# A change to a kernel

A Trainium2 kernel in raw Bass. Each change is traced through the code before it is run; then its result is given, and at the end why.

## The inputs

From the reference program:

~~~python
D_MODEL = 1024
BATCH = 1
SEQ = 256
DEPTH = 2
N_BRANCH = 4
MIX_W = D_MODEL // N_BRANCH
HEAD_DIM = 64
CONV_A_K = 31
NA_HEADS = MIX_W // HEAD_DIM
NA_ROWS = 8
NA_COLS = 16
GRID_W = 64
DIL_HEADS = MIX_W // HEAD_DIM
DIL_PAIRS = ((128, 1), (512, 4), (2048, 16))
SWA_Q_HEADS = MIX_W // HEAD_DIM
SWA_KV_HEADS = SWA_Q_HEADS // 2
SWA_WINDOW = 128
Q_BLOCK = 128
ROPE_THETA = 500000.0
ROPE_DIMS = HEAD_DIM // 4
D_FF = 2816
FFN_CONV_K = 3
EPS = 1e-6
NEG_INF = -1e30
IN_SIZES = (
    N_BRANCH * D_MODEL,
    2 * MIX_W,
    3 * NA_HEADS * HEAD_DIM,
    3 * DIL_HEADS * HEAD_DIM,
    SWA_Q_HEADS * HEAD_DIM,
    2 * SWA_KV_HEADS * HEAD_DIM,
)
N_IN = sum(IN_SIZES)
IN_SPLITS = [int(s) for s in np.cumsum(IN_SIZES)[:-1]]
DEPTH_2 = 1
CHUNK = 128
SSD_INNER = D_MODEL
SSD_HEADDIM = 64
SSD_HEADS = SSD_INNER // SSD_HEADDIM
SSD_GROUPS = 2
SSD_STATE = 128
SSD_CONV = 4
SSD_CONV_DIM = SSD_INNER + 2 * SSD_GROUPS * SSD_STATE
LRU_WIDTH = D_MODEL
LRU_BLOCKS = 4
def setup_inputs(seed=0):
    out = dict(first_inputs(seed))
    for name, value in second_inputs(seed + 1).items():
        if name != "x":
            out[name + "_2"] = value
    return out
def setup_inputs(seed=0):
    import zlib
    import numpy as np
    out = dict(_drawn_inputs(seed))
    spreads = {}
    factors = {'g_mix': 3.23,
     'gate_b': 8.0,
     'a_conv_b': 4.246,
     'a_ln_g': 3.628,
     'a_ln_b': 8.0,
     'na_qn': 8.0,
     'na_kn': 8.0,
     'na_rpb': 3.077,
     'dil_qn': 8.0,
     'dil_kn': 8.0,
     'swa_qn': 8.0,
     'swa_kn': 8.0,
     'swa_sink': 8.0,
     'ffn_conv_b': 4.457,
     'norm_mix_2': 3.556,
     'ssd_conv_b_2': 5.661,
     'ssd_norm_2': 29.068,
     'lru_conv_b_2': 8.386,
     'lru_b_a_2': 35.22,
     'lru_b_i_2': 50.322,
     'norm_ffn_2': 14.743,
     'ffn_conv_b_2': 21.062,
     'norm_final_2': 23.243,
     'ssd_d_2': 64.0}
    for name, (base, spread) in spreads.items():
        noise = np.random.default_rng([zlib.crc32(name.encode()), seed]).standard_normal(out[name].shape)
        drawn = base * np.exp(spread * noise) if base else spread * noise
        out[name] = __import__('jax').numpy.asarray(drawn.astype(out[name].dtype))
    for name, factor in factors.items():
        out[name] = (out[name] * factor).astype(out[name].dtype)
    return out
~~~

## The kernel

This version passes the check below. Parts that the changes do not touch are left out, as marked.

~~~python
from contextlib import ExitStack, contextmanager
import numpy as np
import concourse.bass as bass
from concourse import mybir
F32 = mybir.dt.float32
F32R = mybir.dt.float32r
ALU = mybir.AluOpType
ACT = mybir.ActivationFunctionType
AX = mybir.AxisListType.X
P = 128
T = 256
D = 1024
CH = D // P
DEPTH = 2
EPS = 1e-6
# ... lines 16 to 28 stand in the diff
UNITS1 = 4 + QKT + VT + 4 * CH + 2 * CH + 3 * FF1
UNITS_BEFORE = 4 + QKT + VT
PAD1 = -UNITS1 % RING
# ... lines 32 to 35 left out
BRANCH_ORDER = [*BRANCH_AT[:LAG + 1]] + [k for c in range(CH - LAG - 1) for k in (OUT_AT[c], BRANCH_AT[c + LAG + 1])] + [*OUT_AT[CH - LAG - 1:]]
PIECES = [
# ... lines 38 to 40 left out
def columns(widths):
    at, out = 0, {}
    for name, w in widths:
        out[name] = at
# ... lines 45 to 51 stand in the diff
FF2 = 3072 // P
RET_PARTS = [(), (), (0, 1), (2, 3), (4,), (5,), (6,), (7,)]
UNITS2 = CH + SSD_T + 1 + 4 + CH + CH + CH + CH + CH + 3 * 2 * CH + CH + 3 * FF2
W15 = T + T // 2
P2, NP2 = columns([("g_mix", CH), ("g_ffn", CH), ("g_out", CH), ("ssd_conv", 5 * SSD_T), ("dt_bias", 1), ("a_log", 1),
                   ("ssd_d", CH), ("ssd_g", CH), ("lru_conv", 5 * CH), ("b_a", CH), ("b_i", CH), ("lam", CH),
                   ("ffn", 4 * FF2)])
K2, NK2 = columns([("perm", P), ("cos", T), ("sin", T), ("causal", W15), ("decay", RET_H * W15),
# ... lines 60 to 67 stand in the diff
        self.eng, self.name, self.per_trip, self.found = eng, name, per_trip, found
        self.n, self.loops, self.n_loops, self.last = {}, [], 0, None
    def value(self, sem, role, back=0):
        v = self.n.get((sem.name, role), 0) - back
        for reg, loop in self.loops:
            per = self.per_trip.get((loop, sem.name, role), 0)
            if per:
                v = reg * per + v
        return v
    def skip(self, sem, k=1, role="wait"):
        self.n[(sem.name, role)] = self.n.get((sem.name, role), 0) + k * STEP.get(sem.name, 1)
    def next(self, sem, k=1, role="wait"):
        self.skip(sem, k, role)
        return self.value(sem, role)
    def inc(self, sem, k=1):
        self.skip(sem, k, "made")
        self.last = sem
        return k * STEP.get(sem.name, 1)
    def made(self, sem, back=0):
        return self.value(sem, "made", back)
# ... lines 88 to 91 left out
        before = dict(self.n)
# ... lines 93 to 100 left out
def program(nc, t, per_trip, found, blocks=3):
    with ExitStack() as ctx:
        def sb(name, n, dt=F32):
            return ctx.enter_context(nc.sbuf_tensor(name, [P, n], dt))
        def signal(name, step=1):
            sem = ctx.enter_context(nc.semaphore(name))
            STEP[sem.name] = step
            return sem
        raw = [sb(f"raw{s}", D) for s in range(RING)]
        w_hi = [sb(f"w_hi{s}", D, F32R) for s in range(RING)]
        w_lo = [sb(f"w_lo{s}", D, F32R) for s in range(RING)]
        both = sb("both", 2 * CH * T, F32R)
        h_hi, h_lo = (both, 0), (both, 1)
        y_hi, y_lo = sb("y_hi", 2 * CH * T, F32R), sb("y_lo", 2 * CH * T, F32R)
        f_hi, f_lo = sb("f_hi", 2 * T, F32R), sb("f_lo", 2 * T, F32R)
        zero = sb("zero", T, F32R)
        x = sb("x", 2 * D)
# ... lines 118 to 124 stand in the diff
        A2R, _ = columns([("v", 2 * D), ("y", CH * T), ("p", 2 * W15)])
        arena = sb("arena", max(NA1, NA2))
        rows, rstd = sb("rows", T), sb("rstd", T)
        small = sb("small", 64)
        pre = sb("pre", 4 * T)
        mixf = sb("mixf", 2 * T)
        prm = sb("prm", max(NP1, NP2))
        psum = ctx.enter_context(nc.psum_tensor("psum", [P, 8 * 512], F32))
        def a1(name, lo, n):
            return arena[:, A1[name] + lo:A1[name] + lo + n]
        def a2(name, lo, n, parts=P, table=A2):
            lo = lo + table[name]
            return arena[0:parts, lo:lo + n] if isinstance(lo, int) else arena[0:parts, bass.ds(lo, n)]
        def ar(name, lo, n, parts=P):
            return a2(name, lo, n, parts, A2R)
        def c2(name, lo, n, parts=P):
            return a2("consts", K2[name] + lo, n, parts)
        def p2(name, lo=0, n=1, parts=P):
            lo = lo + P2[name]
            return prm[0:parts, lo:lo + n] if isinstance(lo, int) else prm[0:parts, bass.ds(lo, n)]
        def seg(h):
# ... lines 146 to 151 stand in the diff
            return buf[:, half * D + lo:half * D + lo + n]
        def slot(s):
            return bank(4 + s, 0, T)
        def turned_chunk(c, lo=0, n=T):
# ... lines 156 to 163 left out
        ident, ones, ones256 = (common[:, K0[n]:K0[n] + P] for n in ("ident", "ones", "ones256"))
        def part_of(buf, c, lo, n):
            whole, part = buf
            return whole[:, (2 * c + part) * T + lo:(2 * c + part) * T + lo + n]
        def chunk(buf, c, n=1):
# ... lines 169 to 173 left out
        unit_done = signal("unit_done")
        slot_free = signal("slot_free")
        act_free = signal("act_free")
        x_in = [signal(f"x_in{q}", 16) for q in range(4)]
        loaded, consts1_full = signal("loaded", 16), signal("consts1_full", 16)
        params_full = signal("params_full", 16)
        bias_full = signal("bias_full", 16)
        init = signal("init")
        vec, act_own = signal("vec"), signal("act_own")
        gate_done = signal("gate_done")
        acc_done = signal("acc_done")
        x_ready, sq_ready, stat_ready = signal("x_ready"), signal("sq_ready"), signal("stat_ready")
        turned_in, diag_ready, part_ready, turned = (signal(n) for n in ("turned_in", "diag_ready", "part_ready", "turned"))
# ... lines 187 to 194 stand in the diff
        yhi_ready, ylo_ready = signal("yhi_ready"), signal("ylo_ready")
        mixf_ready = signal("mixf_ready")
        fhi_ready, flo_ready = signal("fhi_ready"), signal("flo_ready")
# ... lines 198 to 221 left out
        def _(sp):
# ... lines 223 to 227 left out
            for s in range(RING):
                sp.dma_start(raw[s][:, :], t["units"][s]).then_inc(raw_full[s], d.inc(raw_full[s]))
            def load(index, s):
                sp.wait_ge(hi_ready, d.next(hi_ready))
                sp.wait_ge(lo_ready, d.next(lo_ready))
                unit = t["units"][index] if isinstance(index, int) else t["units"][bass.ds(index, 1)].rearrange("a p c -> p (a c)")
# ... lines 234 to 281 left out
        def _(act):
            d = Desk(act, "act", per_trip, found)
            units_hi = [0]
            def high(n=1):
                for _ in range(n):
                    if not d.loops and d.n.get((hi_ready.name, "made"), 0) >= total_units:
                        return
                    s = units_hi[0] % RING
                    units_hi[0] += 1
                    act.wait_ge(raw_full[s], d.next(raw_full[s]))
                    act.wait_ge(unit_done, d.next(unit_done, 1, "slot"))
                    act.activation(w_hi[s][:, :], raw[s][:, :], ACT.Copy).then_inc(hi_ready, d.inc(hi_ready))
# ... lines 294 to 322 left out
            def copy_low(k):
                src, dst = low_part(k)
                act.activation(dst, src, ACT.Copy).then_inc(low_out, d.inc(low_out))
            def exps(p, h):
# ... lines 327 to 329 left out
                for r in range(2):
                    last = act.activation(bank(h, r * T, T), bank(h, r * T, T), ACT.Exp,
                                          bias=small[:, c + 2 + r:c + 3 + r], accum_out=small[:, c + 4 + r:c + 5 + r])
                if q_tile >= SWA_TILE:
                    head = q_tile - SWA_TILE + 2 * h
                    last = act.activation(small[:, c + 6:c + 8], small[:, c + 2:c + 4], ACT.Exp,
                                          bias=prm[:, P1["sink"] + head:P1["sink"] + head + 1])
                last.then_inc(exp_ready, d.inc(exp_ready))
            def turned_scores(h):
                act.wait_ge(pt_ready, d.next(pt_ready))
                act.activation(a1("pts", h * 512, 512), bank(2), ACT.Copy).then_inc(pts_ready, d.inc(pts_ready))
            def y_high(p):
                act.wait_ge(o_ready, d.next(o_ready))
                act.activation(chunk(y_hi, PIECES[p][4]), bank(3, T, T), ACT.Copy).then_inc(yhi_ready, d.inc(yhi_ready))
            d.skip(unit_done, RING)
            act.wait_ge(init, d.next(init))
            for layer in range(DEPTH):
                def load_params1():
                    act.dma_start(prm[:, :], t["params1"][layer])\
                        .then_inc(params_full, d.inc(params_full))
                    if layer == 0:
                        high()
# ... lines 352 to 361 stand in the diff
                for k in range(2):
# ... lines 363 to 396 stand in the diff
                    gate_tiles[0] += 1
# ... lines 398 to 406 stand in the diff
                    if p == LN_AT + 1:
                        act.wait_ge(hf_ready, d.next(hf_ready))
                        act.activation(a1("sg", 0, 2 * T), a1("conv", 0, 2 * T), ACT.Square).then_inc(sq_ready, d.inc(sq_ready))
                    if p == LN_AT + 2:
                        act.wait_ge(var_ready, d.next(var_ready))
                        act.activation(rows[:, :], bank(3, 0, T), ACT.Copy).then_inc(var_out, d.inc(var_out))
                    if not more:
                        act.activation(rows[:, :], rows[:, :], ACT.Sqrt, bias=small[:, 60:61]).then_inc(sd_ready, d.inc(sd_ready))
# ... lines 415 to 425 left out
                    else:
                        for k in range(2):
                            act.wait_ge(hf_ready, d.next(hf_ready))
                            act.activation(a1("sg", k * T, T), a1("conv", k * T, T), ACT.Silu,
                                           bias=prm[:, P1["ln_b"] + k:P1["ln_b"] + k + 1]).then_inc(act_own, d.inc(act_own))
                        act.wait_ge(d.last, d.made(d.last))
                        act.activation(chunk(y_hi, 0, 2), a1("sg", 0, 2 * T), ACT.Copy).then_inc(yhi_ready, d.inc(yhi_ready))
# ... lines 433 to 483 left out
            def next_slot():
                slots[0] += 1
                return (slots[0] - 1) % RING
# ... lines 487 to 692 left out
        def _(pe):
            d = Desk(pe, "pe", per_trip, found)
            n_units, n_slots = [0], [0]
            def next_slot():
                s = n_slots[0] % RING
                n_slots[0] += 1
                return s
            def mm3(out, hi, lo, r_hi, r_lo, start, stop, **kw):
                pe.matmul(out, hi, r_hi, start=start, stop=False, **kw)
                pe.matmul(out, lo, r_hi, start=False, stop=False, **kw)
                return pe.matmul(out, hi, r_lo, start=False, stop=stop, **kw)
            def blocks_of(w, k):
                return w[:, k * P:(k + 1) * P]
            def unit():
                s = n_units[0] % RING
                n_units[0] += 1
                pe.wait_ge(lo_ready, d.next(lo_ready))
                return s
            def linear_unit(src_hi, src_lo, first=None, free=slot_free):
                s = unit()
                o = slot(next_slot())
                if free is not None:
                    pe.wait_ge(free, d.next(free))
                for c in range(CH):
                    if first is not None:
                        pe.wait_ge(first, d.next(first))
                    last = mm3(o, blocks_of(w_hi[s], c), blocks_of(w_lo[s], c), chunk(src_hi, c), chunk(src_lo, c),
                               c == 0, c == CH - 1)
                last.then_inc(unit_done, d.inc(unit_done))
            def up_unit(first=None):
                s = unit()
                k = next_slot()
                pe.wait_ge(slot_free, d.next(slot_free))
# ... lines 726 to 732 left out
            def value_part(part):
                s = unit()
                if part == 0:
                    pe.wait_ge(slot_free, d.next(slot_free, 2))
                    pair[:] = [next_slot(), next_slot()]
                for half in range(2):
                    for c in range(CH // 2):
                        at = part * (CH // 2) + c, half * P, P
                        last = mm3(slot(pair[half]), part_of(h_hi, *at), part_of(h_lo, *at),
# ... lines 742 to 757 stand in the diff
                    last = mm3(bank(2 * half + g), hi[:, at:at + P], lo[:, at:at + P],
                               w_hi[s][:, g * 512:(g + 1) * 512], w_lo[s][:, g * 512:(g + 1) * 512],
# ... lines 760 to 782 left out
            def turn_norm():
                pe.wait_ge(slot_free, d.value(slot_free, "wait", -RING))
# ... lines 785 to 792 left out
            def scores(p):
                q_tile, k_tile = PIECES[p][:2]
                for h in range(2):
                    lo, hi = h * HD, (h + 1) * HD
                    for r in range(2):
                        at = A1["qk"] + q_tile * T + r * P
                        ak = A1["qk"] + k_tile * T
                        last = pe.matmul(bank(h, r * T, T), arena[lo:hi, at:at + P], arena[lo:hi, ak:ak + T],
                                         start=True, stop=True)
                    last.then_inc(s_ready, d.inc(s_ready))
# ... lines 803 to 844 left out
            for layer in range(DEPTH):
                turn_norm()
# ... lines 847 to 902 stand in the diff
                    turn_scores(p, 1)
                    if more:
                        scores(p + 1)
                    fill()
# ... lines 907 to 919 left out
                    if p in (LN_AT, LN_AT + 1):
                        pe.wait_ge(yhi_ready, d.value(yhi_ready, "wait", -1))
                        pe.wait_ge(ylo_ready, d.value(ylo_ready, "wait", -1))
# ... lines 923 to 1153 left out
        def _(dve):
# ... lines 1155 to 1224 left out
                        dve.tensor_scalar(small[:, c + 2:c + 4], small[:, c:c + 2], prm[:, P1["sink"] + head:P1["sink"] + head + 1], -1.0, ALU.max, ALU.mult)\
# ... lines 1226 to 1228 left out
            def weights(p, h):
# ... lines 1230 to 1235 left out
                dve.reciprocal(small[:, c + 4:c + 6], small[:, c + 4:c + 6]).then_inc(vec, d.inc(vec))
                dve.wait_ge(d.last, d.made(d.last))
                dve.tensor_tensor(a1("sc", (2 * (p % 2) + h) * 512, 512).rearrange("p (r k) -> p r k", r=2), bank(h).rearrange("p (r k) -> p r k", r=2),
                                  small[:, c + 4:c + 6].to_broadcast([P, 2, T]), ALU.mult).then_inc(sc_ready, d.inc(sc_ready))
# ... lines 1240 to 1245 left out
            dve.memset(a1("u", 0, 2 * (T + TAPS - 1)), 0.0).then_inc(vec, d.inc(vec))
            dve.memset(small[:, 60:61], EPS).then_inc(init, d.inc(init))
            dve.sem_inc(slot_free, RING)
# ... lines 1249 to 1258 left out
            for layer in range(DEPTH):
                norm(P1["g_mix"], new_params=True)
                for k in range(2):
                    dve.wait_ge(sg_ready, d.next(sg_ready))
                    lo = k * (T + TAPS - 1) + TAPS // 2
                    dve.tensor_tensor(a1("u", lo, T), slot(k), a1("sg", k * T, T), ALU.mult)\
                        .then_inc(slot_free if k else vec, d.inc(slot_free if k else vec, RING if k else 1))
                dve.wait_ge(slot_free, d.made(slot_free))
                d.skip(unit_done, RING + QKT + VT + 4 * CH)
                taps = iter(range(TAPS))
                def conv_taps(n):
                    for _ in range(n):
# ... lines 1271 to 1306 stand in the diff
                conv_taps(3)
                weights(0, 1)
                conv_taps(TAPS)
                for p in range(len(PIECES)):
                    if p + 1 < len(PIECES):
                        softmax_scores(p + 1)
                    else:
                        dve.wait_ge(sd_ready, d.next(sd_ready))
                        dve.reciprocal(rstd[:, :], rows[:, :]).then_inc(vec, d.inc(vec))
# ... lines 1316 to 1328 left out
                    if p == LN_AT:
                        dve.wait_ge(mean_ready, d.next(mean_ready))
# ... lines 1331 to 1337 stand in the diff
                    gat = a1("gates", c * 4 * T, 4 * T)
                    part = a1("sc", b * 512, 512)
                    dve.wait_ge(unit_done, d.next(unit_done))
                    dve.scalar_tensor_tensor(part, gat[:, 0:512], 1.0, one, ALU.add, ALU.mult).then_inc(vec, d.inc(vec))
                    dve.scalar_tensor_tensor(two, gat[:, 512:1024], 1.0, two, ALU.add, ALU.mult).then_inc(vec, d.inc(vec))
                    dve.wait_ge(d.last, d.made(d.last))
                    dve.tensor_tensor(part[:, T:2 * T], two[:, T:2 * T], part[:, T:2 * T], ALU.add).then_inc(vec, d.inc(vec))
                    dve.tensor_tensor(two[:, 0:T], two[:, 0:T], part[:, 0:T], ALU.add).then_inc(vec, d.inc(vec))
                    dve.wait_ge(d.last, d.made(d.last))
                    dve.tensor_tensor(two[:, 0:T], two[:, 0:T], part[:, T:2 * T], ALU.add).then_inc(mixf_ready, d.inc(mixf_ready))
# ... lines 1348 to 1351 left out
                    dve.sem_inc(slot_free, d.inc(slot_free, 2))
# ... lines 1353 to 1360 left out
                def ffn(j, b):
                    at = (lambda k, o: prm[:, bass.ds(j * 8 + (P1["ffn"] + 4 * k + o), 1)])
                    buf = [pre[:, (2 * b + k) * T:(2 * b + k + 1) * T] for k in range(2)]
# ... lines 1364 to 1392 left out
            def next_slot():
                slots[0] += 1
                return (slots[0] - 1) % RING
# ... lines 1396 to 1488 left out
                dve.tensor_copy(a2("qk", b * T, T), slot(s)).then_inc(slot_free, d.inc(slot_free))
# ... lines 1490 to 1497 left out
                dve.tensor_copy(a2("qk", (RING + q) * T, T), slot(s)).then_inc(slot_free, d.inc(slot_free))
# ... lines 1499 to 1565 left out
                dve.tensor_tensor(a2("qk", c * T, T), a2("qk", c * T, T), c2("cos", 0, T), ALU.mult)\
                    .then_inc(vec, d.inc(vec))
                dve.tensor_tensor(tmp, bank(1 + c % 3, 0, T), c2("sin", 0, T), ALU.mult)\
                    .then_inc(vec, d.inc(vec))
                dve.wait_ge(d.last, d.made(d.last))
                dve.tensor_tensor(a2("qk", c * T, T), a2("qk", c * T, T), tmp, ALU.add)\
# ... lines 1572 to 1636 left out
                shifted_taps(chunk(pre, b), s, "ffn", j, 4, 3, cg_ready)
# ... lines 1638 to 1659 left out
def constants():
    q = np.arange(T)
    common = np.zeros((P, NK0), np.float32)
    common[:, K0["ident"]:K0["ident"] + P] = np.eye(P)
    common[:, K0["ones"]:K0["ones"] + P] = 1.0 / D
# ... lines 1665 to 1686 stand in the diff
    swa = np.where(np.abs(diff) <= 128, 0.0, NEG)
    for name, m in (("dil", dil), ("swa", swa)):
        k1[:, K1[name]:K1[name] + 2 * T] = m.reshape(2, P, T).transpose(1, 0, 2).reshape(P, 2 * T)
    return common, k1
def cols(w, order):
    w = w[:, order]
    return w.reshape(CH, P, -1, P).transpose(2, 1, 0, 3).reshape(-1, P, D)
# ... lines 1694 to 1699 stand in the diff
    return v.reshape(-1, P).T
def interleave(*parts):
    return np.stack(parts, 1).reshape(-1, *parts[0].shape[1:])
# ... lines 1703 to 1709 left out
def block1_layout(a):
    units, params, bias = [], [], []
# ... lines 1712 to 1717 left out
    swa_heads = np.concatenate([np.arange(64) + 64 * h for h in (0, 2, 1, 3)])
    for l in range(DEPTH):
        w = a["w_in"][l]
# ... lines 1721 to 1729 stand in the diff
        wo = rows_of(a["w_out"][l])
        units.append(np.stack(lag2([(u,) for u in wb], wo)))
        up = cols(a["w_up"][l], np.arange(2 * 2816))
# ... lines 1733 to 1736 left out
        def put(name, m):
            p[:, P1[name]:P1[name] + m.shape[1]] = m
        put("g_mix", per_part(a["g_mix"][l]))
        put("g_ffn", per_part(a["g_ffn"][l]))
        put("gate_b", per_part(a["gate_b"][l].reshape(-1)[gate_order]))
        cw = a["a_conv_w"][l]
        put("conv_w", np.concatenate([cw[:, :P].T, cw[:, P:].T], 1))
# ... lines 1744 to 1751 stand in the diff
        put("ffn", ff.transpose(3, 2, 1, 0).reshape(P, FF1 * 8))
# ... lines 1753 to 1759 stand in the diff
    part, q = np.arange(P), np.arange(T)
    k[part ^ 1, K2["perm"] + part] = 1.0
    inv = np.float32(1.0) / (np.float32(10000.0) ** np.linspace(0.0, 1.0, 64, dtype=np.float32))
    ang = q.astype(np.float32)[None, :] * inv[part // 2][:, None]
# ... lines 1764 to 1774 left out
def block2_layout(a):
    w = a["w_in_2"][0]
    o = np.cumsum([0, 1024, 1536, 16, 1024, 1024, 512, 512, 1024, 1024, 3072])
    z, xbc, dt, ly, lx, qk, v, g, gates = (cols(w, np.arange(lo, hi)) for lo, hi in (
# ... lines 1779 to 1788 left out
    units = [lx, dt, xbc, interleave(lru, qk[:4]), qk[4:], ly, gb[1], v, z, g, gb[0], gb[2], wo, ff]
    p = np.zeros((P, NP2), np.float32)
    def put(name, m):
        p[:m.shape[0], P2[name]:P2[name] + m.shape[1]] = m
# ... lines 1793 to 1806 left out
    put("ffn", taps(a["ffn_conv_w_2"][0], a["ffn_conv_b_2"][0]))
# ... lines 1808 to 1812 left out
    units, params1, bias1 = block1_layout(a)
    units2, params2 = block2_layout(a)
    units += units2
    common, k1 = constants()
# ... lines 1817 to 1830 left out
~~~

## The check

Each version is built for the chip and then run in the instruction-level simulator with its race detector on. The run must end, and the outputs must be finite and agree with the reference within bounds. A version can fail by a data race, a semaphore race, a deadlock, NaN or inf, wrong values, a read of memory that it has not written, or a refusal by the build. The simulator fills memory that was never written with NaN and refuses most reads of bytes that still belong to an earlier tile.

## Change 1, to the kernel above

~~~diff
--- before.py
+++ after.py
@@ -16,13 +16,13 @@
 NEG = -1e30
 RING = 4
 HD = 64
+ROPE = 16
 NG1 = 4
 QKT = 11
 VT = 5
 TAPS = 31
 FF1 = 2816 // P
-TAPS_BESIDE = (2, 3, 3, 3, 1, 1, 1, 1, 1, 1, 1)
-K_TILES = ((2, 3), (6, 7), (10,))
+GROUP_TILES = (4, 4, 3)
 LAG = 3
 LN_AT = 2
 SCALE = 0.125
@@ -45,7 +45,7 @@
         at += w
     return out, at
 P1, NP1 = columns([("g_mix", CH), ("g_ffn", CH), ("gate_b", 4 * CH), ("conv_w", 2 * TAPS), ("conv_b", 2),
-                   ("ln_g", 2), ("ln_b", 2), ("qk_g", QKT), ("sink", 4), ("ffn", 8 * FF1)])
+                   ("ln_g", 2), ("ln_b", 2), ("sink", 4), ("ffn", 8 * FF1)])
 SSD_T = 12
 HEADS, GROUPS = 16, 2
 RET_H = 4
@@ -60,8 +60,7 @@
                    ("sel", HEADS * P), ("hot", 2 * RET_H * RET_H)])
 NSOFT = 2 * HEADS + CH
 K0, NK0 = columns([("ident", P), ("ones", P), ("ones256", P)])
-K1, NK1 = columns([("hstat", QKT * 2 * QKT), ("hsel", QKT * P), ("perm", P), ("cos", T), ("sin", T),
-                   ("dil", 2 * T), ("swa", 2 * T)])
+K1, NK1 = columns([("cos", 2 * ROPE), ("sin", 2 * ROPE), ("dil", 2 * T), ("swa", 2 * T)])
 STEP = {}
 class Desk:
     def __init__(self, eng, name, per_trip, found):
@@ -118,7 +117,7 @@
         common = sb("common", NK0)
         A1, NA1 = columns([("gates", 4 * CH * T), ("qk", QKT * T), ("v", 2 * VT * P), ("u", 2 * (T + TAPS - 1)),
                            ("conv", 2 * T), ("sg", 2 * T), ("sc", 4 * 2 * T), ("pts", 2 * 2 * T),
-                           ("consts", NK1), ("bias", 4 * 2 * T)])
+                           ("consts", NK1), ("bias", 4 * 2 * T), ("gain", 6 * HD)])
         A2, NA2 = columns([("xb", CH * T), ("r", CH * T), ("i", CH * T), ("qk", CH * T), ("xbc", SSD_T * T),
                            ("xdt", 2 * D), ("cb", GROUPS * W15), ("seg", 3 * W15), ("dt", 2 * T), ("tab", 4 * HEADS),
                            ("merged", CH * T), ("consts", NK2)])
@@ -146,6 +145,15 @@
             return a2("seg", h % 4 * W15, W15) if h % 4 < 3 else pre[:, 0:W15]
         def ck(name, lo, n, parts=P):
             return arena[0:parts, A1["consts"] + K1[name] + lo:A1["consts"] + K1[name] + lo + n]
+        def group_bank(g, half):
+            return bank(4 + 2 * (g % 2) + half)
+        def group_squares(g):
+            heads = 2 * GROUP_TILES[g]
+            return a1("gates", 16 * T, 1024).rearrange("p (r h d) -> p r h d", r=2, d=HD)[:, :, 0:heads]
+        def group_tokens(g, half, lo, n):
+            return a1("gates", 20 * T + g % 2 * 1024 + half * 512 + lo, n)
+        def head_factors(buf, g):
+            return buf[:, 0:4 * QKT].rearrange("p (r h) -> p r h", r=2)[:, :, 8 * g:8 * g + 2 * GROUP_TILES[g]]
         def bank(b, lo=0, n=512):
             return psum[:, b * 512 + lo:b * 512 + lo + n]
         def tok(buf, half, lo=0, n=D):
@@ -187,8 +195,9 @@
         low_out, sum_ready = signal("low_out"), signal("sum_ready")
         sd_ready, rest_ready, hf_ready = signal("sd_ready"), signal("rest_ready"), signal("hf_ready")
         hhi_ready, hlo_ready = signal("hhi_ready"), signal("hlo_ready")
-        sg_ready, qc_ready, qr_ready = signal("sg_ready"), signal("qc_ready"), signal("qr_ready")
-        bc_ready, qn_ready, pm_ready, rope_ready = (signal(n) for n in ("bc_ready", "qn_ready", "pm_ready", "rope_ready"))
+        sg_ready, gain_ready = signal("sg_ready"), signal("gain_ready")
+        qsq_ready, qsum_ready, qsd_ready, kn_ready, qt_ready, qk_ready = (
+            signal(n) for n in ("qsq_ready", "qsum_ready", "qsd_ready", "kn_ready", "qt_ready", "qk_ready"))
         conv_ready, mean_ready, var_ready, var_out = (signal(n) for n in ("conv_ready", "mean_ready", "var_ready", "var_out"))
         s_ready, negm_ready, exp_ready, sc_ready = (signal(n) for n in ("s_ready", "negm_ready", "exp_ready", "sc_ready"))
         pt_ready, pts_ready, o_ready = (signal(n) for n in ("pt_ready", "pts_ready", "o_ready"))
@@ -352,10 +361,8 @@
                 norm(load_params1, P1["g_mix"], 2 if layer else 3, True)
                 act.activation(prm[:, P1["gate_b"]:P1["gate_b"] + 4 * CH], prm[:, P1["gate_b"]:P1["gate_b"] + 4 * CH], ACT.Copy, scale=0.5)\
                     .then_inc(act_own, d.inc(act_own))
-                q_gains = prm[:, P1["qk_g"]:P1["qk_g"] + 12].rearrange("p (a b) -> p a b", b=4)[:, :, 0:2]
-                act.activation(q_gains, q_gains, ACT.Copy, scale=SCALE).then_inc(act_own, d.inc(act_own))
                 act.wait_ge(d.last, d.made(d.last))
-                act.dma_start(a1("bias", 0, 4 * 2 * T), t["bias1"][layer])\
+                act.dma_start(a1("bias", 0, 4 * 2 * T + 6 * HD), t["bias1"][layer])\
                     .then_inc(bias_full, d.inc(bias_full))
                 high()
                 d.skip(unit_done, 2)
@@ -363,34 +370,48 @@
                     high()
                     act.wait_ge(unit_done, d.next(unit_done))
                     act.activation(a1("sg", k * T, T), slot(2 + k), ACT.Sigmoid).then_inc(sg_ready, d.inc(sg_ready))
-                for k in range(QKT):
+                q_gains = a1("gain", 0, 6 * HD).rearrange("p (a b d) -> p a b d", a=3, b=2)[:, :, 0]
+                act.wait_ge(bias_full, d.next(bias_full))
+                act.activation(q_gains, q_gains, ACT.Copy, scale=SCALE).then_inc(gain_ready, d.inc(gain_ready))
+                act.activation(small[:, 57:58], small[:, 60:61], ACT.Sqrt)
+                def squares(g):
+                    act.wait_ge(unit_done, d.next(unit_done, 4))
+                    for half in range(2):
+                        act.activation(a1("gates", 16 * T + half * 512, GROUP_TILES[g] * P), group_bank(g, half)[:, 0:GROUP_TILES[g] * P], ACT.Square)\
+                            .then_inc(qsq_ready, d.inc(qsq_ready))
+                def roots(g):
+                    act.wait_ge(qsum_ready, d.next(qsum_ready))
+                    act.activation(head_factors(rows, g), head_factors(rows, g), ACT.Sqrt, scale=1.0 / HD, bias=small[:, 60:61])\
+                        .then_inc(qsd_ready, d.inc(qsd_ready))
+                def queries(g):
+                    act.wait_ge(kn_ready, d.next(kn_ready))
+                    for half in range(2):
+                        last = act.activation(group_tokens(g, half, 0, 2 * P), group_bank(g, half)[:, 0:2 * P], ACT.Copy)
+                        if GROUP_TILES[g] < 4:
+                            last = act.activation(a1("v", (half * VT + VT - 1) * P, P), group_bank(g, half)[:, 3 * P:4 * P], ACT.Copy)
+                    last.then_inc(act_free, d.inc(act_free, 2))
+                def turned_tiles(b, j, n):
+                    act.wait_ge(qt_ready, d.next(qt_ready))
+                    act.activation(a1("qk", j * T, n * T), bank(b, 0, n * T), ACT.Copy).then_inc(qk_ready, d.inc(qk_ready))
+                high(4)
+                for g in range(3):
+                    squares(g)
+                    high(2)
+                    roots(g)
+                    if g:
+                        turned_tiles(0, 4 * g - 4, 2)
+                        turned_tiles(1, 4 * g - 2, 2)
                     high()
-                    act.wait_ge(unit_done, d.next(unit_done))
-                    act.activation(a1("gates", (8 + k) * T, T), slot(k % RING), ACT.Square)
-                    act.activation(a1("qk", k * T, T), slot(k % RING), ACT.Copy, scale=prm[:, P1["qk_g"] + k:P1["qk_g"] + k + 1])\
-                        .then_inc(qc_ready, d.inc(qc_ready))
-                def values(j):
-                    act.wait_ge(unit_done, d.next(unit_done, 2))
-                    for half in range(2):
-                        act.activation(a1("v", (half * VT + 2 * j) * P, 2 * P), slot((QKT + 2 * j + half) % RING), ACT.Copy)\
-                            .then_inc(act_free, d.inc(act_free))
-                high()
-                act.activation(small[:, 57:58], small[:, 60:61], ACT.Sqrt)
-                high()
-                act.wait_ge(stat_ready, d.next(stat_ready))
-                act.activation(rows[:, 0:4 * QKT], bank(0, 0, 4 * QKT), ACT.Sqrt, bias=small[:, 60:61])\
-                    .then_inc(sd_ready, d.inc(sd_ready))
+                    queries(g)
+                    high()
                 act.activation(small[:, 62:63], small[:, 60:61], ACT.Exp)
-                values(0)
-                high()
-                high()
-                values(1)
+                act.wait_ge(unit_done, d.next(unit_done, 4))
+                for half in range(2):
+                    last = act.activation(a1("v", half * VT * P, 4 * P), group_bank(3, half), ACT.Copy)
+                last.then_inc(act_free, d.inc(act_free, 2))
                 high()
                 exps(0, 0)
-                act.wait_ge(unit_done, d.next(unit_done))
-                v = a1("v", 0, 2 * VT * P).rearrange("p (h c) -> p h c", h=2)[:, :, (VT - 1) * P:VT * P]
-                act.activation(v, slot((QKT + VT - 1) % RING).rearrange("p (h c) -> p h c", h=2), ACT.Copy)\
-                    .then_inc(act_free, d.inc(act_free))
+                turned_tiles(2, 8, 2)
                 gate_tiles = [0]
                 def gate():
                     g = gate_tiles[0]
@@ -398,9 +419,9 @@
                     act.wait_ge(unit_done, d.next(unit_done))
                     act.activation(a1("gates", g * T, T), slot((UNITS_BEFORE + g) % RING), ACT.Tanh, scale=0.5,
                                    bias=prm[:, P1["gate_b"] + g:P1["gate_b"] + g + 1]).then_inc(act_free, d.inc(act_free))
-                high()
+                gate()
                 exps(0, 1)
-                gate()
+                turned_tiles(2, 10, 1)
                 for p in range(len(PIECES)):
                     more = p + 1 < len(PIECES)
                     high()
@@ -742,16 +763,6 @@
                                    w_hi[s][:, c * T:(c + 1) * T], w_lo[s][:, c * T:(c + 1) * T],
                                    part == 0 and c == 0, part == 1 and c == CH // 2 - 1)
                 last.then_inc(unit_done, d.inc(unit_done))
-            def value_unit():
-                s = unit()
-                o = slot(next_slot())
-                pe.wait_ge(act_free, d.next(act_free))
-                for half in range(2):
-                    for c in range(CH):
-                        at = c, half * P, P
-                        last = mm3(o[:, half * P:(half + 1) * P], part_of(h_hi, *at), part_of(h_lo, *at),
-                                   blocks_of(w_hi[s], c), blocks_of(w_lo[s], c), c == 0, c == CH - 1)
-                last.then_inc(unit_done, d.inc(unit_done))
             def token_rows(s, hi, lo, c, half, final=False, first=False):
                 at = c * T + half * P
                 for g in range(2):
@@ -847,56 +858,48 @@
                 linear_unit(h_hi, h_lo, hlo_ready)
                 for _ in range(3):
                     linear_unit(h_hi, h_lo)
-                def statistic(j):
-                    pe.wait_ge(qc_ready, d.next(qc_ready))
+                def group_unit(g, part):
+                    s = unit()
+                    if part == 0:
+                        free = slot_free if g < 2 else act_free
+                        pe.wait_ge(free, d.next(free, 2))
+                        next_slot(), next_slot()
                     for half in range(2):
-                        last = pe.matmul(bank(0, half * 2 * QKT + 2 * j, 2), a1("gates", (8 + j) * T + half * P, P),
-                                         ck("hstat", j * 2 * QKT + 2 * j, 2), start=True, stop=True)
-                    return last
-                def partner(j):
-                    pe.matmul(bank(1 + j % 2, 0, T), ck("perm", 0, P), a1("qk", j * T, T), start=True, stop=True)\
-                        .then_inc(pm_ready, d.inc(pm_ready))
-                def beside_tile(j):
-                    last = statistic(j)
-                    if j >= 6:
-                        pe.wait_ge(rope_ready, d.next(rope_ready))
-                    if j >= 4:
-                        partner(j)
-                    return last
-                def spread():
-                    for n, tiles in enumerate(K_TILES):
-                        for k, j in enumerate(tiles):
-                            for half in range(2):
-                                for h in range(2):
-                                    at = half * 2 * QKT + 2 * j + h
-                                    last = pe.matmul(bank(n, k * T + half * P, P)[h * HD:(h + 1) * HD, :], rstd[:, at:at + 1].to_broadcast([P, HD]),
-                                                     ident, start=True, stop=True)
-                        last.then_inc(bc_ready, d.inc(bc_ready))
-                for j in range(QKT):
-                    linear_unit(h_hi, h_lo, free=None if 4 <= j < 8 else slot_free)
-                    if j == 0:
-                        pe.wait_ge(consts1_full, 16)
-                    else:
-                        beside_tile(j - 1)
-                value_part(0)
-                statistic(QKT - 1).then_inc(stat_ready, d.inc(stat_ready))
-                pe.wait_ge(rope_ready, d.next(rope_ready))
-                partner(QKT - 1)
-                value_part(1)
-                pe.wait_ge(qr_ready, d.next(qr_ready))
-                pe.wait_ge(rope_ready, d.next(rope_ready, 2))
-                spread()
-                value_part(0)
-                value_part(1)
-                pe.wait_ge(qn_ready, d.next(qn_ready, 5))
-                scores(0)
-                value_unit()
+                        for c in range(2):
+                            at = 2 * part + c, half * P, P
+                            cols = slice(c * 512, (c + 1) * 512)
+                            last = mm3(group_bank(g, half), part_of(h_hi, *at), part_of(h_lo, *at), w_hi[s][:, cols], w_lo[s][:, cols],
+                                       part == 0 and c == 0, part == 3 and c == 1)
+                    last.then_inc(unit_done, d.inc(unit_done))
+                def turn_tiles(g, tiles, b):
+                    for k, j in enumerate(tiles):
+                        for half in range(2):
+                            last = pe.transpose(bank(b, k * T + half * P, P), group_tokens(g, half, j * P, P), ident)
+                    last.then_inc(qt_ready, d.inc(qt_ready))
                 def fill():
                     linear_unit(h_hi, h_lo, free=act_free)
+                for g in range(4):
+                    for part in range(4):
+                        group_unit(g, part)
+                        if g >= 2 and part == 0:
+                            if g == 3:
+                                pe.wait_ge(qk_ready, d.next(qk_ready, 2))
+                            turn_tiles(g - 2, (0, 1), 0)
+                            turn_tiles(g - 2, (2, 3), 1)
+                        if g == 3 and part == 2:
+                            pe.wait_ge(qk_ready, d.next(qk_ready, 2))
+                            scores(0)
+                pe.wait_ge(act_free, d.value(act_free, "wait", -1))
+                turn_tiles(2, (0, 1), 2)
                 fill()
+                pe.wait_ge(qk_ready, d.next(qk_ready))
+                turn_tiles(2, (2,), 2)
+                for p in range(len(PIECES)):                fill()
                 for p in range(len(PIECES)):
                     more = p + 1 < len(PIECES)
                     fill()
+                    if p == 0:
+                        pe.wait_ge(qk_ready, d.next(qk_ready))
                     turn_scores(p, 0)
                     fill()
                     pe.wait_ge(pts_ready, d.next(pts_ready))
@@ -1271,36 +1274,54 @@
                         i = next(taps, None)
                         if i is not None:
                             tap(i)
-                def rope_start(j):
-                    dve.scalar_tensor_tensor(a1("pts", j % 2 * T, T), slot(j % RING), prm[:, P1["qk_g"] + j:P1["qk_g"] + j + 1], ck("cos", 0, T), ALU.mult, ALU.mult)\
-                        .then_inc(slot_free, d.inc(slot_free))
-                def rope_end(j):
-                    o = bank(1 + j % 2, 0, T)
-                    dve.wait_ge(pm_ready, d.next(pm_ready))
-                    dve.tensor_tensor(o, o, ck("sin", 0, T), ALU.mult).then_inc(vec, d.inc(vec))
-                    dve.wait_ge(d.last, d.made(d.last))
-                    dve.tensor_tensor(a1("qk", j * T, T), o, a1("pts", j % 2 * T, T), ALU.add).then_inc(rope_ready, d.inc(rope_ready))
+                def gained(g):
+                    n_keys = 2 * GROUP_TILES[g] - 4
+                    gains = a1("gain", 2 * g * HD, 2 * HD).rearrange("p (a d) -> p a d", a=2)
+                    for half in range(2):
+                        b = group_bank(g, half)
+                        dve.wait_ge(qsq_ready, d.next(qsq_ready))
+                        for k, heads in enumerate((4, n_keys)):
+                            part = b[:, k * 2 * P:k * 2 * P + heads * HD].rearrange("p (h d) -> p h d", d=HD)
+                            dve.tensor_tensor(part, part, gains[:, k].unsqueeze(1).broadcast_to([P, heads, HD]), ALU.mult).then_inc(vec, d.inc(vec))
+                    dve.reduce_sum(head_factors(rows, g), group_squares(g), AX).then_inc(qsum_ready, d.inc(qsum_ready))
+                def rope(g):
+                    heads = 2 * GROUP_TILES[g]
+                    whole = [group_bank(g, half)[:, 0:heads * HD].rearrange("p (h d) -> p h d", d=HD)[:, :, 0:ROPE] for half in range(2)]
+                    other = [a1("pts", half * 8 * ROPE, heads * ROPE).rearrange("p (h d) -> p h d", d=ROPE) for half in range(2)]
+                    def angle(name, half, lo=0, n=ROPE):
+                        return ck(name, half * ROPE + lo, n).unsqueeze(1).broadcast_to([P, heads, n])
+                    n = ROPE // 2
+                    dve.wait_ge(vec, d.made(vec))
+                    for half in range(2):
+                        for lo in (0, n):
+                            dve.tensor_tensor(other[half][:, :, lo:lo + n], whole[half][:, :, n - lo:2 * n - lo], angle("sin", half, lo, n), ALU.mult)\
+                                .then_inc(vec, d.inc(vec))
+                    for half in range(2):
+                        dve.wait_ge(vec, d.made(vec, 2 - half))
+                        dve.tensor_tensor(whole[half], whole[half], angle("cos", half), ALU.mult).then_inc(vec, d.inc(vec))
+                    for half in range(2):
+                        dve.wait_ge(vec, d.made(vec, 1))
+                        dve.tensor_tensor(whole[half], whole[half], other[half], ALU.add).then_inc(vec, d.inc(vec))
+                def keys(g):
+                    n_keys = 2 * GROUP_TILES[g] - 4
+                    dve.wait_ge(vec, d.made(vec))
+                    for half in range(2):
+                        part = group_bank(g, half)[:, 2 * P:2 * P + n_keys * HD].rearrange("p (h d) -> p h d", d=HD)
+                        out = group_tokens(g, half, 2 * P, n_keys * HD).rearrange("p (h d) -> p h d", d=HD)
+                        last = dve.tensor_tensor(out, part, head_factors(rstd, g)[:, half, 4:].to_broadcast([P, n_keys, HD]), ALU.mult)
+                    last.then_inc(kn_ready, d.inc(kn_ready))
+                conv_taps(10)
+                dve.wait_ge(gain_ready, d.next(gain_ready))
                 dve.wait_ge(consts1_full, 16)
-                for j in range(QKT):
-                    if j >= 5:
-                        rope_end(j - 1)
-                    if j >= 4:
-                        dve.wait_ge(qc_ready, d.next(qc_ready, 1 if j > 4 else 5))
-                        rope_start(j)
-                    conv_taps(TAPS_BESIDE[j])
-                rope_end(QKT - 1)
-                dve.wait_ge(sd_ready, d.next(sd_ready))
-                dve.reciprocal(rstd[:, 0:4 * QKT], rows[:, 0:4 * QKT]).then_inc(qr_ready, d.inc(qr_ready))
-                conv_taps(2)
-                dve.wait_ge(rope_ready, d.made(rope_ready))
-                for n, tiles in enumerate(K_TILES):
-                    dve.wait_ge(bc_ready, d.next(bc_ready))
-                    for k, j in enumerate(tiles):
-                        dve.tensor_tensor(a1("qk", j * T, T), a1("qk", j * T, T), bank(n, k * T, T), ALU.mult)\
-                            .then_inc(qn_ready, d.inc(qn_ready))
-                    if n == 2:
-                        conv_taps(2)
-                dve.wait_ge(bias_full, d.next(bias_full))
+                for g in range(3):
+                    gained(g)
+                    conv_taps(2)
+                    dve.wait_ge(qsd_ready, d.next(qsd_ready))
+                    dve.reciprocal(head_factors(rstd, g), head_factors(rows, g)).then_inc(vec, d.inc(vec))
+                    if g:
+                        rope(g)
+                    keys(g)
+                    conv_taps(3)
                 softmax_scores(0)
                 conv_taps(1)
                 weights(0, 0)
@@ -1331,7 +1352,7 @@
                         for k in range(2):
                             dve.tensor_tensor(a1("conv", k * T, T), a1("conv", k * T, T), bank(3, 0, T), ALU.subtract)\
                                 .then_inc(hf_ready if k else vec, d.inc(hf_ready if k else vec))
-                dve.wait_ge(act_free, d.next(act_free, VT + 4 * CH))
+                dve.wait_ge(act_free, d.next(act_free, 8 + 4 * CH))
                 def mix(c):
                     b = c % 2
                     one, two = bank(4 + 2 * b), bank(5 + 2 * b)
@@ -1665,22 +1686,10 @@
     common[:, K0["ones256"]:K0["ones256"] + P] = 1.0 / 256
     k1 = np.zeros((P, NK1), np.float32)
     part = np.arange(P)
-    for j in range(QKT):
-        for h in range(2):
-            k1[h * HD:(h + 1) * HD, K1["hstat"] + j * 2 * QKT + 2 * j + h] = 1.0 / HD
-            k1[2 * j + h, K1["hsel"] + j * P + h * HD:K1["hsel"] + j * P + (h + 1) * HD] = 1.0
-    dim = part % HD
-    partner = np.where(dim < 8, part + 8, np.where(dim < 16, part - 8, part))
-    k1[partner, K1["perm"] + part] = 1.0
-    inv = 500000.0 ** (-np.arange(0, 16, 2) / 16.0)
-    ang = np.float32(q)[None, :] * np.float32(inv)[:, None]
-    cos, sin = np.ones((P, T)), np.zeros((P, T))
-    for p in range(P):
-        if dim[p] < 16:
-            cos[p] = np.cos(ang[dim[p] % 8])
-            sin[p] = np.sin(ang[dim[p] % 8]) * (-1 if dim[p] < 8 else 1)
-    k1[:, K1["cos"]:K1["cos"] + T] = cos
-    k1[:, K1["sin"]:K1["sin"] + T] = sin
+    inv = 500000.0 ** (-np.arange(0, ROPE, 2) / ROPE)
+    ang = np.float32(q)[:, None] * np.float32(inv)[None, :]
+    for name, m in (("cos", np.concatenate([np.cos(ang)] * 2, 1)), ("sin", np.concatenate([-np.sin(ang), np.sin(ang)], 1))):
+        k1[:, K1[name]:K1[name] + 2 * ROPE] = m.reshape(2, P, ROPE).transpose(1, 0, 2).reshape(P, 2 * ROPE)
     diff = q[:, None] - q[None, :]
     count = sum(((diff % dil == 0) & (np.abs(diff) <= w // 2)).astype(int) for w, dil in ((128, 1), (512, 4), (2048, 16)))
     dil = np.where(count > 0, np.log(np.maximum(count, 1)), NEG)
@@ -1694,6 +1703,9 @@
 def cols_by_two(w, order):
     w = w[:, order]
     return w.reshape(2, CH // 2, P, -1, 2 * P).transpose(3, 0, 2, 1, 4).reshape(-1, P, D)
+def cols_by_four(w, order):
+    w = w[:, order]
+    return w.reshape(4, CH // 4, P, -1, 4 * P).transpose(3, 0, 2, 1, 4).reshape(-1, P, D)
 def rows_of(w):
     return w.reshape(-1, P, D)
 def per_part(v):
@@ -1721,9 +1733,9 @@
         o = np.cumsum([0, 4096, 512, 768, 768, 256, 256])
         gate_order = np.arange(4096).reshape(4, CH, P).transpose(1, 0, 2).ravel()
         na, dil, sq, kv = o[2], o[3], o[4], o[5]
-        qk = np.concatenate([na + np.arange(512), dil + np.arange(512), sq + swa_heads, kv + np.arange(128)])
-        v = np.concatenate([na + 512 + np.arange(256), dil + 512 + np.arange(256), kv + 128 + np.arange(128)])
-        units += [cols(w, o[1] + np.arange(512)), cols(w, qk), cols_by_two(w, v[:-P]), cols(w, v[-P:]), cols(w, gate_order)]
+        qkv = np.concatenate([na + np.arange(512), dil + np.arange(512), sq + swa_heads, kv + np.arange(256),
+                              na + 512 + np.arange(256), dil + 512 + np.arange(256)])
+        units += [cols(w, o[1] + np.arange(512)), cols_by_four(w, qkv), cols(w, gate_order)]
         wb = a["w_branch"][l].copy().reshape(4, 256, D)
         wb[3] = wb[3][swa_heads]
         wb = wb.reshape(4 * 2, P, CH, P).transpose(2, 1, 0, 3).reshape(CH, P, D)
@@ -1744,8 +1756,7 @@
         put("conv_b", per_part(a["a_conv_b"][l]))
         put("ln_g", per_part(a["a_ln_g"][l]))
         put("ln_b", per_part(a["a_ln_b"][l]))
-        gains = ["na_qn"] * 2 + ["na_kn"] * 2 + ["dil_qn"] * 2 + ["dil_kn"] * 2 + ["swa_qn"] * 2 + ["swa_kn"]
-        put("qk_g", np.stack([np.tile(a[g][l], 2) for g in gains], 1))
+        gains = np.concatenate([a[g][l] for g in ("na_qn", "na_kn", "dil_qn", "dil_kn", "swa_qn", "swa_kn")])
         put("sink", np.broadcast_to(a["swa_sink"][l], (P, 4)))
         fw, fb = a["ffn_conv_w"][l].reshape(3, 2, FF1, P), a["ffn_conv_b"][l].reshape(2, FF1, P)
         ff = np.concatenate([fw, fb[None]], 0)
@@ -1753,7 +1764,7 @@
         params.append(p)
         b = a["na_rpb"][l][:, dr[:, :, None, None], delta[None, None, :, :]]
         b = np.where(inside[None, None, None], b, np.float32(NEG)).transpose(0, 1, 3, 2, 4).reshape(4, 2, P, T)
-        bias.append(b.transpose(2, 0, 1, 3).reshape(P, 4 * 2 * T))
+        bias.append(np.concatenate([b.transpose(2, 0, 1, 3).reshape(P, 4 * 2 * T), np.broadcast_to(gains, (P, 6 * HD))], 1))
     return units, np.stack(params), np.stack(bias)
 def constants2():
     k = np.zeros((P, NK2), np.float32)
~~~

### Trace

1. The diff in order, no judgement.
- Constants: `ROPE = 16`, `GROUP_TILES = (4, 4, 3)` replace `TAPS_BESIDE`, `K_TILES`. QKT = 11, VT = 5 and UNITS_BEFORE stay.
- P1 loses `qk_g`. K1 loses `hstat`, `hsel`, `perm`, and its cos/sin become per token. A1 gains `gain`, 6*HD columns right after `bias`.
- New views: `group_bank` (banks 4 to 7), `group_squares` (gates 16T), `group_tokens` (gates 20T), `head_factors`.
- Semaphores: gain, qsq, qsum, qsd, kn, qt, qk replace qc, qr, bc, qn, pm, rope.
- ACT: a wider bias DMA, gain scaling, squares, roots, queries, turned_tiles, values, and one `gate()` before the piece loop.
- PE: `value_unit` goes. `group_unit` and `turn_tiles` come, with a changed section before the piece loop.
- DVE: `gained`, `rope`, `keys`; the act_free wait becomes 8 + 4*CH.
- Host: constants, `cols_by_four`, the column order `qkv`, gains appended to bias.

2. Does the unit count still fit? Four linear units come first, then `for g in range(4)` with `for part in range(4)` gives 16 units. 4 + 16 = 20 = 4 + 11 + 5 = UNITS_BEFORE. On the host, `qkv` holds 512 + 512 + 256 + 128 for q and k, 128 for the swa value, and 512 for the other values: 2048 columns, 4 groups of 512, 16 units. The counts agree up to the gates.

3. Are PSUM slots reused safely? The four linear units take slots 0 to 3. `group_unit` advances two slots at part 0: groups 0 to 3 take banks (4,5), (6,7), (4,5), (6,7). Groups 0 and 1 wait slot_free at 6 and 8; DVE made it 4 at the start plus 4 after the GLU. Groups 2 and 3 wait act_free 2 and 4. `queries(0)` and `queries(1)` each add 2 after kn_ready, so both ACT and DVE are done with the banks. Covered by `last.then_inc(act_free, d.inc(act_free, 2))`.

4. Square against the in-place gain: ACT reads the bank in `squares`, and DVE multiplies it after `dve.wait_ge(qsq_ready, d.next(qsq_ready))`, one per half. The reduce follows both waits. `squares(g+1)` rewrites gates 16T only after `roots(g)` waited qsum_ready. Squares end at 16T + 1024 = 20T, where the tokens start. No overlap.

5. Rope reads PSUM once and SBUF once per instruction, which is legal for VectorE. `other` is complete for both halves before the add: for the first add, `d.made(vec, 1)` covers the four sine products and the first cosine product. For the second, made has grown by one, so the second cosine product is covered too. `keys` waits `d.made(vec)`, which includes the reciprocal. A same-engine read after write needs that wait, and it is there.

6. Tokens: groups 0 and 2 share a buffer. `keys(2)` and `queries(2)` need group 2's unit_done, and PE placed `turn_tiles(0, ...)` after part 0 of group 2, hence before its last part. Matmuls complete in program order by the Trainium skill's TensorE page, so those reads are over. For `turn_tiles(2, (0, 1), 2)` PE waits act_free at 4 + 1 = 5. ACT reaches 6 only in `queries(2)`, after kn_ready. Good.

7. Gains: ACT waits bias_full before scaling, DVE waits gain_ready before its first gain read and later bias reads. The DMA of 4*2*T + 6*HD fits the adjacent arena columns and the host array.

8. Now the section before the piece loop on PE:
`fill()`
`turn_tiles(2, (2,), 2)`
`for p in range(len(PIECES)):                fill()`
`for p in range(len(PIECES)):`
The third line is valid Python, a one-line loop. It issues one whole gate unit per piece before the real loop. Is something removed elsewhere to pay for it? The real loop keeps its `fill()` calls and gains only a qk_ready wait. The old code had a single `fill()` before the loop, and that one stays.

9. How many pieces? Scores take two heads per piece; 4 + 4 + 4 heads make 6 pieces. PIECES itself is left out, but the loop also uses LN_AT + 2 = 4, so there are at least five. The passing PE consumed 4*CH = 32 gate units, because ACT frees one per gate and UNITS1 counts 4*CH. With the extra line PE consumes about 38.

10. act_free by hand. Increments in the layer: 3*2 from `queries`, 2 from values, 32 from gates: 40, the number DVE waits for with `8 + 4 * CH`. PE's count up to the last fill: 4 for groups 2 and 3, then one per fill. With 32 fills the last fill's wait is for 36. With 38 it is 42, above 40. PE would then stop, and ACT makes no more act_free increments until work that depends on PE. PE's calls in lines 907 to 919 are left out; a guard there could change that total, so an earlier block is examined.

11. Before the real loop PE must finish fills 0 to 6 for six pieces. Fill 6 waits act_free at 4 + 7 = 11: 8 from groups plus 3 gates. Fill 5 needs 10, two gates. It also needs unit 25 converted by ACT. ACT before its loop runs one `gate()`, so act_free is 9. It then needs `turned_tiles(2, 10, 1)`, which PE's earlier `turn_tiles(2, (2,), 2)` supplies. In piece 0 it runs `high()` and enters the left-out lines.

12. Can ACT supply the rest there? `turned_scores` waits pt_ready, which comes from PE's `turn_scores(0, ...)`, after the extra loop. In the passing order PE issued only fill 0 and fill 1 before that first turn, so ACT needs no more than those gates before its wait. Conversions are bounded too: visible highs, taking norm's argument 3 plus the one in load_params as four, are 4 + 1 + 2 + 4 + 12 + 1 = 24, and piece 0 adds one: units 0 to 24, reaching fill 4. Fill 5 wants unit 25. So PE likely waits lo_ready or act_free while ACT waits pt_ready. The exact hidden order of ACT in piece 0 is not printed.

13. Could a race come first? The extra fills still wait act_free and lo_ready before touching banks 4 to 7 and w_hi. Nothing unordered is added. If they somehow all passed, gate weights would be exhausted and branch units read as gate units, but the count in step 10 stops PE before that.

14. Weighing. The group rewrite itself is ordered where printed. The one-line loop of `fill()` gives PE five or six surplus units with no matching gate, high or free. It stalls in piece 0 through a cycle of act_free or lo_ready against pt_ready, and at the latest at act_free 42 against 40. This does not depend on the schedule. The forecast is a deadlock.

Verdict before the run: it deadlocks (chance of passing: 3 in 100).

### Result

The version deadlocked.

~~~text
DeadlockException: Deadlock detected!
simulate(): machine quiescent with 19 timeline(s) still parked — deadlock:
  core 0 I-11990: parked on SemWait { wait: SyncWait { sync_type: semaphore, id: 148, ant_name: Some("s_ready"), wait_mode: sem_ge_imm, wait_value: Some(3), wait_reg: None }, receive_overhead_ns: 7 }
  core 0 I-141: parked on SemWait { wait: SyncWait { sync_type: semaphore, id: 104, ant_name: Some("hi_ready"), wait_mode: sem_ge_imm, wait_value: Some(27), wait_reg: None }, receive_overhead_ns: 0 }
  core 0 I-3969: parked on SemWait { wait: SyncWait { sync_type: semaphore, id: 105, ant_name: Some("lo_ready"), wait_mode: sem_ge_imm, wait_value: Some(27), wait_reg: None }, receive_overhead_ns: 12 }
[cut]
~~~

## Trying a fix

Steps 8 to 12 found it. In the cut message, `lo_ready` 27 is the count for fill 6, unit 26, so likely PE's wait; `s_ready` 3 is `softmax_scores(1)` lacking `scores(1)`, which stands after the stray loop. A repair must remove that loop and restore 32 gate units.

~~~diff
--- before.py
+++ after.py
@@ -895,5 +895,4 @@
                 pe.wait_ge(qk_ready, d.next(qk_ready))
                 turn_tiles(2, (2,), 2)
-                for p in range(len(PIECES)):                fill()
                 for p in range(len(PIECES)):
                     more = p + 1 < len(PIECES)
~~~

One fill again precedes the piece loop, as in the passing version. PE's fills then wait up to `act_free` 36 against 40 made, and ACT's visible conversions before the loop total 24 in both versions. Both sides count six `qk_ready` steps, and `slot_free` balances at 8. The deadlock should go. The risk is a race or wrong value in the later pieces or in the second layer, which the deadlock kept hidden; the printed waits look complete. Chance of passing: 90 in 100.

The patched version passed the check.

The pass confirms that the stray line was the fault and that no further one showed in the check; the patched version was not run on a chip. The patch cures it, takes out one line, adds no wait and gives up nothing of the change. The forecast's 24 conversions count norm's argument as `high` calls and its 36 takes the other fills as 32; both rest on left-out lines.

## Why change 1 failed

The rule is the code's own semaphore arithmetic: two engines that run in order hang when each one's wait needs an increment that stands behind the other's wait. Before the change a single `fill()` led into the piece loop, so `turn_scores(0, ...)` was reached on supplies that ACT makes before it waits for that turn. A chip would hang as well, since no increment is left to meet the waits (not run).

The trace in hindsight. The forecast was right. Steps 8 to 12 decided it: the surplus loop, then PE held while ACT needs what PE issues after it. ACT's own parked wait is not in the part of the message that is printed, so `pt_ready` as that wait is inferred.

Step 12 is false in its count: "units 0 to 24, reaching fill 4". The wait for `lo_ready` 27 means 26 units were converted, units 0 to 25, so fill 5 got its weights and fill 6 is the one held. That count rested on left-out lines, norm's argument read as conversions and the order of ACT in piece 0, which step 12 admitted was not printed.

The result settles step 12's doubt between `lo_ready` and `act_free`: the parked wait is on `lo_ready`. Step 10's 42 against 40 was never reached. Step 14 is false where it puts the latest stop "at act_free 42 against 40": with 40 made, the wait for 41 comes first and would hold PE.

Step 13 is also false where it says that "the count in step 10 stops PE before that". By step 10's own count, the 33rd to the 36th fill wait for act_free 37 to 40, which the eight increments of the groups and the 32 of the gates do supply, so four branch units could be read as gate units before the wait for 41 held PE. The run stopped long before that point.

The pass of the patched version bears out step 14's "The group rewrite itself is ordered where printed", which the deadlock had left untested from PE's first piece on.

To carry over. When a change adds calls that consume a unit on one engine, recount the units and frees that the supplying engine can make before its next wait on that same engine, as well as the totals for the layer.
